# A change to a kernel

A Trainium2 kernel in raw Bass. Each change is traced through the code before it is run; then its result is given, and at the end why.

## The inputs

From the reference program:

~~~python
D_MODEL = 1024
BATCH = 1
SEQ = 1024
DEPTH = 1
D_MIX = D_MODEL
A_GROUPS = 8
A_GROUP_DIM = 64
A_WIDTH = A_GROUPS * A_GROUP_DIM
A_CONV = 3
DN_HEADS = 4
DN_HEAD_DIM = 128
DN_WIDTH = DN_HEADS * DN_HEAD_DIM
DN_CONV = 4
CHUNK = 64
D_FF = 2816
FF_CONV = 3
P_IN = 3 * A_WIDTH + 4 * DN_WIDTH + 2 * DN_HEADS
N_MOD = 6
EPS = 1e-6
kernel_name = "hybrid_shortconv_gdn_convffn_adaln"
_drawn_inputs = setup_inputs
def setup_inputs(seed: int = 0) -> dict:
    key = jax.random.key(seed)
    ks = jax.random.split(key, 20)
    f32 = jnp.float32
    def nrm(k, shape, s):
        return jax.random.normal(k, shape, f32) * s
    def gain(k, shape):
        return 1.0 + 0.02 * jax.random.normal(k, shape, f32)
    dt = jnp.exp(jax.random.uniform(ks[10], (DEPTH, DN_HEADS), f32, math.log(1e-3), math.log(1e-1)))
    return {
        'x': nrm(ks[0], (BATCH, SEQ, D_MODEL), 1.0),
        'c': nrm(ks[1], (BATCH, D_MODEL), 1.0),
        'ada_w': nrm(ks[2], (DEPTH, D_MODEL, N_MOD * D_MODEL), 0.5 * D_MODEL ** -0.5),
        'ada_b': nrm(ks[3], (DEPTH, N_MOD * D_MODEL), 0.02),
        'norm1_w': gain(ks[4], (DEPTH, D_MODEL)),
        'w_in': nrm(ks[5], (DEPTH, D_MODEL, P_IN), D_MODEL ** -0.5),
        'conv_a_w': nrm(ks[6], (DEPTH, A_CONV, A_WIDTH), A_CONV ** -0.5),
        'norm_a_w': gain(ks[7], (DEPTH, A_WIDTH)),
        'conv_qkv_w': nrm(ks[8], (DEPTH, DN_CONV, 3 * DN_WIDTH), DN_CONV ** -0.5),
        'a_log': jnp.log(jax.random.uniform(ks[9], (DEPTH, DN_HEADS), f32, 1.0, 16.0)),
        'dt_bias': dt + jnp.log(-jnp.expm1(-dt)),
        'norm_dn_w': gain(ks[11], (DEPTH, DN_HEAD_DIM)),
        'w_out': nrm(ks[12], (DEPTH, D_MIX, D_MODEL), D_MIX ** -0.5),
        'norm2_w': gain(ks[13], (DEPTH, D_MODEL)),
        'w_up': nrm(ks[14], (DEPTH, D_MODEL, 2 * D_FF), D_MODEL ** -0.5),
        'conv_ff_w': nrm(ks[15], (DEPTH, FF_CONV, 2 * D_FF), FF_CONV ** -0.5),
        'w_down': nrm(ks[16], (DEPTH, D_FF, D_MODEL), D_FF ** -0.5),
        'norm_f_w': gain(ks[17], (D_MODEL,)),
    }
def setup_inputs(seed=0):
    import zlib
    import numpy as np
    out = dict(_drawn_inputs(seed))
    spreads = {}
    factors = {'norm1_w': 6.676,
     'norm_a_w': 8.0,
     'a_log': 3.026,
     'norm_dn_w': 8.0,
     'norm2_w': 8.0,
     'norm_f_w': 2.887}
    for name, (base, spread) in spreads.items():
        noise = np.random.default_rng([zlib.crc32(name.encode()), seed]).standard_normal(out[name].shape)
        drawn = base * np.exp(spread * noise) if base else spread * noise
        out[name] = __import__('jax').numpy.asarray(drawn.astype(out[name].dtype))
    for name, factor in factors.items():
        out[name] = (out[name] * factor).astype(out[name].dtype)
    return out
~~~

## The kernel

This version passes the check below. Parts that the changes do not touch are left out, as marked.

~~~python
import math
from contextlib import ExitStack
import concourse.bass as bass
from concourse import mybir
F32 = mybir.dt.float32
F32R = mybir.dt.float32r
ALU = mybir.AluOpType
ACT = mybir.ActivationFunctionType
AX_X = mybir.AxisListType.X
P = 128
KIB = 1024
BANK = 512
def ds(start, n):
    return bass.ds(start, n)
def build_program(nc, x, c, ada_w, ada_b, norm1_w, w_in, conv_a_w, norm_a_w, conv_qkv_w, a_log,
                  dt_bias, norm_dn_w, w_out, norm2_w, w_up, conv_ff_w, w_down, norm_f_w, out):
    L, D = x.shape[1], x.shape[2]
# ... lines 18 to 20 left out
    NH = a_log.shape[1]
    KT = D // P
    TT = L // P
    AT = AW // P
# ... lines 25 to 27 left out
    GROUP = 64
    LEVELS = 7
    assert (L, D, AT, NH, DNW) == (1024, 1024, 4, 4, NH * P) and FT % 2 == 0
    ctx = ExitStack()
    with ctx:
        base = 16512 + 64
        def sb(name, offset, shape, dt=F32):
            return nc.alloc_sbuf_tensor_at(name, [P] + shape, dt, offset=offset)
        o_h = base
        o_q, o_k, o_v, o_z = (base + (64 + 16 * n) * KIB for n in range(4))
        o_a = base + 128 * KIB
        o_w = base + 144 * KIB
        o_c = base + 200 * KIB
        h = sb("h", o_h, [TT, 2, KT, P], F32R)
        q_t = sb("q_t", o_q, [NH, L])
        k_t = sb("k_t", o_k, [NH, L])
        v_t = sb("v_t", o_v, [NH, L])
        z_t = sb("z_t", o_z, [NH, L])
        a_t = sb("a_t", o_a, [AT, L])
        cursor = [o_c]
        def small(name, shape, dt=F32):
            n = 4 * math.prod(shape)
            t = sb(name, cursor[0], shape, dt)
            cursor[0] += (n + 31) // 32 * 32
            assert cursor[0] <= 229344, cursor
            return t
        ident = small("ident", [P])
# ... lines 55 to 60 stand in the diff
        NC_ROWS = 2 * 2 * FT
        col_a = small("col_a", [NA_ROWS])
        col_b = small("col_b", [NB_ROWS])
        col_c = small("col_c", [NC_ROWS])
        mod = small("mod", [NMOD * KT])
        c_act = small("c_act", [KT])
        scale1 = small("scale1", [KT])
        scale2 = small("scale2", [KT])
# ... lines 69 to 81 left out
        tmp_g = sb("tmp_g", o_w + 52 * KIB + 4 * LEVELS * P, [TT, NH])
        tmp_m = sb("tmp_m", o_w + 52 * KIB + 4 * LEVELS * P + 128, [TT, NH])
# ... lines 84 to 86 left out
        rows_a = sb("rows_a", o_w + 24 * KIB, [P])
        rows_b = sb("rows_b", o_w + 24 * KIB + 512, [P])
        rows_c = sb("rows_c", o_w + 24 * KIB + 1024, [P])
        ada_first = [sb(f"ada_first{n}", o, [KT, BANK]) for n, o in enumerate((o_q, o_k, o_v, o_a))]
        ba_rows = sb("ba_rows", o_q + 8 * KIB, [L])
        x_lo4 = sb("x_lo4", o_z, [4, D])
        x_hi4 = sb("x_hi4", o_w + 8 * KIB, [4, D])
        squares = sb("squares", o_w + 36 * KIB, [2, D])
        hf = sb("hf", o_w + 36 * KIB, [KT, BANK])
        WSLOTS = 3
        w_split = sb("w_split", o_w, [WSLOTS, 2, KT, P], F32R)
# ... lines 98 to 103 stand in the diff
            shape = [NH, P] if slots is None else [slots, NH, P]
            return sb(name, o_w + 2 * n * KIB, shape)
        kc = dn("kc", 0)
        egb = dn("egb", 1)
        dec = dn("dec", 2)
        pm_a = dn("pm_a", 3)
        pm_b = dn("pm_b", 4)
        lt = dn("lt", 5, 2)
# ... lines 112 to 122 left out
        osq = sb("osq", o_w + 32 * KIB, [2, L])
        h_room = sb("h_room", o_h, [TT, 2, 2, BANK])
        wo_raw_a = h_room[:, 0:AT, :, 1, :]
        diag_a = h_room[:, AT, :, 1, :]
        wo_split = [sb("wo_split_0", o_a, [2, 2, D], F32R), sb("wo_split_2", o_w, [2, 2, D], F32R),
                    sb("wo_split_4", o_w + 16 * KIB, [2, 2, D], F32R), sb("wo_split_6", o_z, [2, 2, D], F32R)]
        wo_raw = sb("wo_raw", o_w + 40 * KIB, [2, D])
        gate_row = sb("gate_row", o_w + 48 * KIB, [D])
        diag = sb("diag", o_w + 52 * KIB, [KT, P])
        x2 = sb("x2", o_k, [TT, D])
        xn2 = sb("xn2", o_a, [2, D])
        hf2 = sb("hf2", o_a + 8 * KIB, [2, KT, P])
        wg_split = sb("wg_split", o_w, [2, KT, P], F32R)
        wu_split = sb("wu_split", o_w + 8 * KIB, [2, KT, P], F32R)
        wd_split = sb("wd_split", o_w + 16 * KIB, [2, 2, D], F32R)
        act_split = sb("act_split", o_q, [2, 2, L], F32R)
        wg_raw = sb("wg_raw", o_w + 32 * KIB, [KT, P])
        wu_raw = sb("wu_raw", o_w + 36 * KIB, [KT, P])
        wd_raw = sb("wd_raw", o_w + 40 * KIB, [D])
        gate2_row = sb("gate2_row", o_w + 44 * KIB, [D])
        cg = sb("cg", o_z, [L])
        cu = sb("cu", o_z + 4 * KIB, [L])
        normf_row = sb("normf_row", o_z + 8 * KIB, [D])
        ps = ctx.enter_context(nc.psum_tensor("ps", [P, 8, BANK], F32))
        def bank(n, count=1, width=None):
            v = ps[:, n:n + count, :].rearrange("p b n -> p (b n)")
            return v if width is None else v.rearrange("p (q n) -> p q n", n=width)
        def sem(name):
            return ctx.enter_context(nc.semaphore(name))
        def sems(name, count):
            return [sem(f"{name}{n}") for n in range(count)]
        class s:
# ... lines 155 to 191 left out
            dn_r = sem("dn_r")
            dn_egb = sem("dn_egb")
            dn_kg = sem("dn_kg")
            dn_o = sem("dn_o")
            dn_qd = sem("dn_qd")
            ya_hi = sem("ya_hi")
            ya_lo = sem("ya_lo")
            wo_hi = sem("wo_hi")
            yb_hi = sem("yb_hi")
            yb_lo = sem("yb_lo")
            gate_row_ready = sem("gate_row_ready")
            wo_gated = sem("wo_gated")
            wg_hi = sem("wg_hi")
            wu_hi = sem("wu_hi")
            wd_gated = sem("wd_gated")
            wd_hi = sem("wd_hi")
            act_hi = sem("act_hi")
            act_lo = sem("act_lo")
            act_past_wait = sem("act_past_wait")
            norm_inv = sem("norm_inv")
            norm_rstd = sem("norm_rstd")
            norm_ss = sem("norm_ss")
            norm_hf = sem("norm_hf")
            gates_in = sem("gates_in")
            gate_act = sem("gate_act")
# ... lines 217 to 228 stand in the diff
            q_norm = sem("q_norm")
            z_taken = sems("z_taken", 2)
            dn_p_b = sem("dn_p_b")
            dn_gb = sem("dn_gb")
            dn_kt = sem("dn_kt")
            dn_cum = sem("dn_cum")
            dn_a = sem("dn_a")
            dn_rr = sem("dn_rr")
            dn_dec = sem("dn_dec")
            dn_kdec = sem("dn_kdec")
            dn_o_copied = sem("dn_o_copied")
            dn_t1 = sem("dn_t1")
            dn_t1_copied = sem("dn_t1_copied")
            dn_b = sem("dn_b")
            dn_v = sem("dn_v")
            dn_um_copied = sem("dn_um_copied")
            gates_ready = sem("gates_ready")
            gate_mm = sem("gate_mm")
            dn_al = sem("dn_al")
            yb_rs_used = sem("yb_rs_used")
            osq_ready = sem("osq_ready")
            ostat_mm = sem("ostat_mm")
            ostat_ln = sem("ostat_ln")
            ostat_rs = sem("ostat_rs")
            yb_ready = sem("yb_ready")
            out_a_mm = sem("out_a_mm")
            x2_out = sem("x2_out")
# ... lines 256 to 262 left out
            act_ready = sem("act_ready")
            x2_mlp = sem("x2_mlp")
            rows_turned = sem("rows_turned")
            norm_ms = sem("norm_ms")
            norm_xn = sem("norm_xn")
            ada_acc = sem("ada_acc")
            ada_first_mm = sem("ada_first_mm")
            mod_step = sem("mod_step")
# ... lines 271 to 276 stand in the diff
            dn_t_b = sem("dn_t_b")
            dn_kk = sem("dn_kk")
            dn_s = sem("dn_s")
            dn_vn = sem("dn_vn")
            dn_st = sem("dn_st")
            diag_ready = sem("diag_ready")
            out_mm = sem("out_mm")
            norm_step = sem("norm_step")
# ... lines 285 to 306 left out
        TURN_BANKS = 5
        BA_BANK = [7, 0]
        def x_rows(tt):
            return x_lo4[:, tt, :] if tt < TH else x_hi4[:, tt - TH, :]
        def unit(store, part, u):
            half = u // KT
            return store[:, half * TH:(half + 1) * TH, part, u % KT, :]
# ... lines 314 to 320 left out
        T_BANK = [0, 2, 0, 2, 0, 2, 0]
# ... lines 322 to 340 left out
        B_LEVELS = list(range(2, LEVELS))
# ... lines 342 to 349 left out
        def halves(ap, lev):
            b = 1 << lev
            return ap.rearrange("p h (a t n) -> p t (h a) n", t=2, n=b)
        def compact(ap, lev):
            return ap.rearrange("p (a n) -> p a n", n=1 << lev)
        def wo_part(k):
            return wo_split[k // 2][:, k % 2, :, :]
        def wo_raw_of(k):
            if k < AT:
                return wo_raw_a[:, k, :, :]
            return wo_raw[:, k % 2, :].rearrange("p (a n) -> p a n", n=BANK)
        block = ctx.enter_context(nc.Block())
        @block.sync
        def _(sp):
# ... lines 364 to 382 left out
            for n in range(4):
                sp.wait_ge(s.x_in[n], 16)
                sp.dma_start(ada_first[n][:, :, :], ada_v[:, :, n * BANK:(n + 1) * BANK]
# ... lines 386 to 390 left out
            def wait(sem, value):
                sp.wait_ge(sem, value)
                if not isinstance(value, int):
                    sp.sem_inc(s.sp_past_wait, 1)
# ... lines 395 to 427 left out
            for k in range(AT):
                sp.dma_start(wo_raw_of(k), wout_v[:, k, :].rearrange("p (a n) -> p a n", n=BANK)
# ... lines 430 to 434 left out
            for k in range(AT, KT):
                sp.wait_ge(s.wo_lo, k - 1)
                sp.dma_start(wo_raw_of(k), wout_v[:, k, :].rearrange("p (a n) -> p a n", n=BANK)
# ... lines 438 to 460 left out
        def _(pool):
            step = [0]
            def built(ins):
                step[0] += 1
                ins.then_inc(s.const_built, 1)
                pool.wait_ge(s.const_built, step[0])
            built(pool.memset(ident[:, :], 0.0))
            built(pool.affine_select(out=ident[:, :], in_=ident[:, :], compare_op=ALU.not_equal, fill=1.0,
                                     base=0, pattern=[[-1, P]], channel_multiplier=1))
            pool.memset(eps_col[:, :], EPS)
            pool.memset(one_col[:, :], 1.0)
            pool.memset(qscale_col[:, :], math.log(P ** -0.5))
            built(pool.memset(ones[:, :], 1.0))
            built(pool.affine_select(out=causal[:, :], in_=ones[:, :], compare_op=ALU.is_ge, fill=0.0,
                                     base=0, pattern=[[1, P]], channel_multiplier=-1))
            gv = group_ones[:, :].rearrange("p (a n) -> p a n", n=GROUP)
            ov = ones[:, :].rearrange("p (a n) -> p a n", n=GROUP)
            built(pool.affine_select(out=gv, in_=ov, compare_op=ALU.is_ge, fill=0.0,
                                     base=0, pattern=[[-GROUP, P // GROUP], [0, GROUP]], channel_multiplier=1))
            built(pool.affine_select(out=gv, in_=gv, compare_op=ALU.is_ge, fill=0.0,
                                     base=GROUP - 1, pattern=[[GROUP, P // GROUP], [0, GROUP]],
                                     channel_multiplier=-1))
            built(pool.memset(level_mask[:, :, :], 0.0))
            for lev in range(LEVELS):
                b = 1 << lev
                nb = P // (2 * b)
                low = b if lev else 0
                m = level_mask[:, lev, :].rearrange("p (a h n) -> p a h n", h=2, n=b)[:, :, 0 if lev else 1, :]
                built(pool.memset(m, 1.0))
                built(pool.affine_select(out=m, in_=m, compare_op=ALU.is_ge, fill=0.0, base=-low,
                                         pattern=[[-2 * b, nb], [0, b]], channel_multiplier=1))
                built(pool.affine_select(out=m, in_=m, compare_op=ALU.is_ge, fill=0.0, base=low + b - 1,
                                         pattern=[[2 * b, nb], [0, b]], channel_multiplier=-1))
            pool.sem_inc(s.consts_ready, 1)
            def split_lo(w, hi, lo, wait, n, done):
                pool.wait_ge(wait, n)
                pool.tensor_tensor(lo, w, hi.bitcast(F32), ALU.subtract).then_inc(done, 1)
            def proj_lo(pos, j):
                slot = W_SLOT[pos]
                split_lo(w_raw[:, slot, :, :], w_split[:, slot, 0, :, :], w_split[:, slot, 1, :, :],
                         s.w_hi_done, nth(pos, j), s.w_lo_done)
            pool.wait_ge(s.c_act_ready, 1)
            pool.wait_ge(s.ada_first_in[0], 16)
            a = ada_first[0]
            pool.tensor_tensor(a[:, :, :], a[:, :, :], c_act[:, :].unsqueeze(2).to_broadcast([P, KT, BANK]),
# ... lines 506 to 536 left out
            def dn_a(n, slot):
# ... lines 538 to 541 left out
                pool.tensor_tensor(qd[:, slot, :, :], q_t[:, :, ds(n * P, P)], egb[:, :, :],
                                   ALU.mult).then_inc(s.dn_qd, 1)
            def ya_lo(k):
                pool.wait_ge(s.ya_hi, k + 1)
                pool.tensor_tensor(h[:, :, 1, ds(k, 1), :].rearrange("p t a n -> p (a t) n"),
                                   a_t[:, ds(k, 1), :].rearrange("p a (t n) -> p (a t) n", n=P),
                                   h[:, :, 0, ds(k, 1), :].bitcast(F32).rearrange("p t a n -> p (a t) n"),
                                   ALU.subtract).then_inc(s.ya_lo, 1)
            def wo_lo(k):
                split_lo(wo_raw_of(k), wo_part(k)[:, 0, :].rearrange("p (a n) -> p a n", n=BANK),
                         wo_part(k)[:, 1, :].rearrange("p (a n) -> p a n", n=BANK), s.wo_hi, k + 1, s.wo_lo)
            def yb_lo(hd):
                pool.wait_ge(s.yb_hi, hd + 1)
                pool.tensor_tensor(h[:, :, 1, AT + hd, :], q_t[:, hd, :].rearrange("p (t n) -> p t n", n=P),
                                   h[:, :, 0, AT + hd, :].bitcast(F32), ALU.subtract).then_inc(s.yb_lo, 1)
            dn_a(0, 0)
            dn_a(1, 1)
            ya_lo(0)
            pool.wait_ge(s.gate_row_ready, 1)
            for slot in range(2):
                pool.wait_ge(s.wo_raw_in[slot], 16 * AT // 2)
            for k in range(AT):
                pool.tensor_tensor(wo_raw_of(k), wo_raw_of(k), gate_row[:, :].rearrange("p (a n) -> p a n", n=BANK),
                                   ALU.mult).then_inc(s.wo_gated, 1)
            with pool.Fori(0, TT // 2 - 1) as i:
                dn_a(2 * i + 2, 0)
# ... lines 568 to 585 left out
            def act_lo(f, slot):
                pool.wait_ge(s.act_hi, f + 1)
                pool.tensor_tensor(act_split[:, slot, 1, :], cg[:, :], act_split[:, slot, 0, :].bitcast(F32),
                                   ALU.subtract).then_inc(s.act_lo, 1)
# ... lines 590 to 608 left out
        def _(act):
            def wait(sem, value):
                act.wait_ge(sem, value)
                if not isinstance(value, int):
                    act.sem_inc(s.act_past_wait, 1)
            def proj_hi(pos, j, free=None):
# ... lines 615 to 618 left out
                act.activation(w_split[:, slot, 0, :, :], w_raw[:, slot, :, :], ACT.Copy).then_inc(s.w_hi_done, 1)
# ... lines 620 to 625 left out
            for tt in range(TT):
# ... lines 627 to 629 left out
                act.activation(squares[:, tt % 2, :], x_rows(tt), ACT.Square,
# ... lines 631 to 635 left out
            for u in range(UNITS):
                wait(s.norm_hf, u + 1)
                act.activation(unit(h, 0, u), hf_unit(u), ACT.Copy).then_inc(s.norm_hi, 1)
# ... lines 639 to 645 left out
            def tap(dst, src, weights, col, done):
                act.activation(dst, src, ACT.Copy, scale=weights[:, ds(col, 1)]).then_inc(done, 1)
            def inverse_norm(n, scale, bias):
                wait(s.stat_mm, n + 1)
                act.activation(sq[:, :], bank(4, 2), ACT.Ln, bias=eps_col[:, 0:1], scale=scale).then_inc(s.stat_ln, 1)
                wait(s.stat_ln, n + 1)
                if bias is None:
                    act.activation(sq[:, :], sq[:, :], ACT.Exp, scale=-0.5).then_inc(s.stat_rs, 1)
                else:
# ... lines 655 to 660 stand in the diff
                act.activation(flat(a_t, j), bank(T_BANK[AX], 2), ACT.Copy).then_inc(s.ax_taken, 1)
                proj_hi(AB, j)
                wait(s.cx_ready, j + 1)
                tap(flat(a_t, j), cx[:, :], col_a, C_CA + 2 * AT + j, s.conv_tapped)
# ... lines 665 to 671 stand in the diff
                inverse_norm(3 * j, 1.0 / GROUP, None)
                proj_hi(V, j)
                wait(s.conv_step, 11 * j + 5)
# ... lines 675 to 681 stand in the diff
                proj_hi(Z, j)
                wait(s.conv_step, 11 * j + 8)
# ... lines 684 to 690 stand in the diff
                if not last:
                    proj_hi(AX, j + 1)
                wait(s.conv_step, 11 * j + 11)
                act.activation(flat(v_t, j), flat(v_t, j), ACT.Silu).then_inc(s.silu_done, 1)
                wait(s.tile_mm, j * NPOS + 7)
                for half in range(2):
                    act.activation(flat(z_t, j)[:, half * BANK:(half + 1) * BANK], bank(T_BANK[Z] + half),
                                   ACT.Silu).then_inc(s.z_taken[half], 1)
# ... lines 699 to 701 left out
            def dn_vc(n):
                wait_reuse(act, s.dn_r, n)
                act.activation(vc[:, :, :], v_t[:, :, ds(n * P, P)], ACT.Copy).then_inc(s.dn_vc, 1)
            def dn_step(n, slot, a, b, c):
                if a:
                    wait_reuse(act, s.dn_p_b, LB * (n - 1))
                    act.activation(lt[:, slot, :, :], g[:, ds(n, 1), :].rearrange("p a h -> p (a h)").unsqueeze(2)
                                   .to_broadcast([P, NH, P]), ACT.Copy).then_inc(s.dn_gb, 1)
                    wait_reuse(act, s.dn_kt, n)
                    wait_reuse(act, s.dn_kg, n)
                    act.activation(kc[:, :, :], k_t[:, :, ds(n * P, P)], ACT.Copy).then_inc(s.dn_kc, 1)
# ... lines 713 to 716 left out
                if c:
                    act.wait_ge(s.dn_r, n - 1)
                    act.activation(rr[:, :, :], bank(6, 1, P), ACT.Copy).then_inc(s.dn_rr, 1)
# ... lines 720 to 726 left out
                if c:
                    act.wait_ge(s.dn_o, n - 1)
                    act.activation(q_t[:, :, ds((n - 2) * P, P)], bank(7, 1, P), ACT.Copy).then_inc(s.dn_o_copied, 1)
                if a:
                    act.wait_ge(s.dn_t1, n + 1)
                    act.activation(tm[:, slot, :, :], bank(0, 1, P), ACT.Copy).then_inc(s.dn_t1_copied, 1)
                if b:
                    act.wait_ge(s.dn_b, (n - 1) * B_STEPS + 3 * (LB - 1))
                    wait_reuse(act, s.dn_v, n - 1)
                    act.activation(um_done[:, :, 0:P // 2], um[:, 1 - slot, :, 0:P // 2],
                                   ACT.Copy).then_inc(s.dn_um_copied, 1)
            def ya_hi(k):
                act.activation(h[:, :, 0, ds(k, 1), :].rearrange("p t a n -> p (a t) n"),
                               a_t[:, ds(k, 1), :].rearrange("p a (t n) -> p (a t) n", n=P),
                               ACT.Copy).then_inc(s.ya_hi, 1)
            def wo_hi(k):
                wait(s.wo_gated, k + 1)
                act.activation(wo_part(k)[:, 0, :].rearrange("p (a n) -> p a n", n=BANK), wo_raw_of(k),
                               ACT.Copy).then_inc(s.wo_hi, 1)
# ... lines 746 to 748 left out
            wait(s.gates_ready, 1)
# ... lines 750 to 754 left out
            act.activation(gate_row[:, :], bank(6, 2), ACT.Copy).then_inc(s.gate_row_ready, 1)
# ... lines 756 to 774 left out
            for pair in range(NH // 2):
                heads = (2 * pair, 2 * pair + 1)
                for hd in heads:
                    if pair:
                        wait(s.yb_rs_used, hd - 1)
                    act.activation(osq[:, hd % 2, :], q_t[:, hd, :], ACT.Square).then_inc(s.osq_ready, 1)
# ... lines 781 to 788 left out
                for hd in heads:
                    wait(s.yb_ready, hd + 1)
                    act.activation(h[:, :, 0, AT + hd, :], q_t[:, hd, :].rearrange("p (t n) -> p t n", n=P),
                                   ACT.Copy).then_inc(s.yb_hi, 1)
# ... lines 793 to 800 left out
            act.activation(wg_split[:, 0, :, :], wg_raw[:, :, :], ACT.Copy).then_inc(s.wg_hi, 1)
            wait(s.wu_raw_in, 16)
            act.activation(wu_split[:, 0, :, :], wu_raw[:, :, :], ACT.Copy).then_inc(s.wu_hi, 1)
            wait(s.ya_lo, AT)
            for tt in range(TT + 1):
                if tt < TT:
# ... lines 807 to 809 left out
                    act.activation(xn2[:, tt % 2, :], x2[:, tt, :], ACT.Square,
# ... lines 811 to 813 left out
                if tt >= 1:
                    t = tt - 1
                    wait(s.norm_hf, M2 + t + 1)
                    act.activation(h[:, t, 0, :, :], hf2[:, t % 2, :, :], ACT.Copy).then_inc(s.norm_hi, 1)
            wait(s.gate_mm, 2)
            act.activation(gate2_row[:, :], bank(2, 2), ACT.Copy).then_inc(s.gate_row_ready, 1)
            def mlp_pair(i, first, last):
                for u in range(2):
# ... lines 822 to 825 left out
                    if more:
                        wait(s.wg_raw_in, 16 * (f + 2))
                        act.activation(wg_split[:, 0, :, :], wg_raw[:, :, :], ACT.Copy).then_inc(s.wg_hi, 1)
# ... lines 829 to 833 left out
                    act.activation(wd_split[:, u, 0, :], wd_raw[:, :], ACT.Copy).then_inc(s.wd_hi, 1)
                    wait(s.up_tile_mm, f + 1)
                    tap(cu[:, :], bank(2, 2), col_b, C_FF2 + FT + f, s.ff_tapped)
                    if more:
                        wait(s.wu_raw_in, 16 * (f + 2))
                        act.activation(wu_split[:, 0, :, :], wu_raw[:, :, :], ACT.Copy).then_inc(s.wu_hi, 1)
                    wait(s.act_ready, f + 1)
                    act.activation(act_split[:, u, 0, :], cg[:, :], ACT.Copy).then_inc(s.act_hi, 1)
# ... lines 842 to 846 left out
            for tt in range(TT):
# ... lines 848 to 850 left out
                act.activation(cg[:, :], x2[:, tt, :], ACT.Square, accum_out=ss[:, tt:tt + 1]).then_inc(s.norm_ss, 1)
# ... lines 852 to 854 left out
        def _(dve):
# ... lines 856 to 859 left out
            def inverse_ms(tt, count, tiles=1):
                cols = slice(tt, tt + tiles)
                dve.wait_ge(s.norm_ss, count)
                dve.tensor_scalar(var[:, cols], ss[:, cols], 1.0 / D, EPS, ALU.mult,
                                  ALU.add).then_inc(s.norm_ms, tiles)
                dve.wait_ge(s.norm_ms, count)
                dve.reciprocal(var[:, cols], var[:, cols]).then_inc(s.norm_inv, tiles)
# ... lines 867 to 893 left out
            for u in range(UNITS + 2):
# ... lines 895 to 905 left out
                if u >= 2 and u % 2:
                    v = u - 2
                    dve.wait_ge(s.norm_hi, v + 1)
                    dve.tensor_tensor(unit(h, 1, v), hf_unit(v), unit(h, 0, v).bitcast(F32),
                                      ALU.subtract).then_inc(s.norm_lo_odd, 1)
            for half in range(2):
                dve.wait_ge(s.ba_mm, (half + 1) * KT)
                dve.tensor_copy(ba_rows[0:2 * NH, half * BANK:(half + 1) * BANK],
# ... lines 914 to 937 left out
            dve.tensor_scalar(neg_beta[:, :, :], beta[:, :, :], -1.0, None, ALU.mult).then_inc(s.gates_ready, 1)
            def flat(store, j):
                return store[:, ds(j, 1), :].rearrange("p a n -> p (a n)")
            def conv_tap(dst, src, weight, lag, done):
                dve.scalar_tensor_tensor(out=dst[:, lag:L], in0=src[:, 0:L - lag], scalar=weight,
                                         in1=dst[:, lag:L], op0=ALU.mult, op1=ALU.add).then_inc(done, 1)
            def conv4(j, dst, src, kind):
                col = C_QKV + kind * NH + j
                steps = 11 * j + 2 + 3 * kind
                dve.wait_ge(s.conv_tapped, 4 * j + 2 + kind)
                conv_tap(dst, src, col_b[:, ds(col + 2 * 3 * NH, 1)], 1, s.conv_step)
                dve.wait_ge(s.conv_step, steps + 1)
# ... lines 950 to 955 stand in the diff
                dve.tensor_tensor(cx[:, :], bank(T_BANK[AC], 2), flat(a_t, j), ALU.mult).then_inc(s.cx_ready, 1)
                dve.wait_ge(s.conv_tapped, 4 * j + 1)
                conv_tap(flat(a_t, j), cx[:, :], col_a[:, ds(C_CA + AT + j, 1)], 1, s.conv_step)
                dve.wait_ge(s.conv_step, 11 * j + 1)
                conv_tap(flat(a_t, j), cx[:, :], col_a[:, ds(C_CA + j, 1)], 2, s.conv_step)
# ... lines 961 to 974 stand in the diff
                dve.tensor_tensor(mod[:, ds(GT1 + j * 8, 8)], bank(6)[:, 0:8],
                                  col_a[:, ds(C_ADAB + GT1 + j * 8, 8)], ALU.add).then_inc(s.mod_taken, 1)
            with dve.Fori(0, NH) as j:
                proj_round(j)
            dve.wait_ge(s.mod_taken, NH)
            dve.scalar_tensor_tensor(out=scale2[:, :], in0=mod[:, SC2:SC2 + KT], scalar=1.0,
                                     in1=col_a[:, C_N2:C_N2 + KT], op0=ALU.add,
                                     op1=ALU.mult).then_inc(s.mod_step, 1)
# ... lines 983 to 988 left out
            def level(lev, n, index, count, slot, pm, p_bank, t_bank, p_mm, t_mm, sem, steps, part):
                mm_count = n * count + index + 1
                done = n * steps + 3 * index
                if part == "P":
# ... lines 993 to 995 left out
                    dve.tensor_tensor(pm[:, :, :], bank(p_bank, 1, P),
                                      level_mask[:, lev:lev + 1, :].to_broadcast([P, NH, P]),
# ... lines 998 to 1000 left out
                u = halves(um[:, slot, :, :], lev)[:, 1, :, :]
                u_update = compact(bank(t_bank)[:, 2 * P:4 * P], lev)
                if lev < LEVELS - 1:
                    tt = halves(tm[:, slot, :, :], lev)[:, 0, :, :]
                    dve.tensor_tensor(tt, tt, compact(bank(t_bank)[:, 0:2 * P], lev),
                                      ALU.subtract).then_inc(sem, 1)
                    dve.tensor_tensor(u, u, u_update, ALU.subtract).then_inc(sem, 1)
                else:
                    wait_reuse(dve, s.dn_v, n)
                    dve.tensor_tensor(halves(um_done[:, :, :], lev)[:, 1, :, :], u, u_update,
                                      ALU.subtract).then_inc(sem, 1)
# ... lines 1012 to 1015 left out
            def dn_step(n, slot, a, b, c):
# ... lines 1017 to 1021 left out
                if a:
# ... lines 1023 to 1028 left out
                    dve.tensor_tensor(dec[:, :, :], bank(0, 1, P), by_head(gc[:, :]), ALU.subtract).then_inc(s.dn_a, 1)
                    after(A_DIFF)
                    dve.tensor_scalar(dec[:, :, :], dec[:, :, :], 0.0, None, ALU.min).then_inc(s.dn_a, 1)
                    dve.tensor_tensor(kdec[:, :], bank(0, 1, P)[:, :, P - 1], gc[:, :],
                                      ALU.subtract).then_inc(s.dn_a, 1)
# ... lines 1034 to 1055 left out
                if a:
                    after(A_LT)
                    dve.tensor_tensor(pm_a[:, :, :], lt[:, slot, :, :],
                                      level_mask[:, 0:1, :].to_broadcast([P, NH, P]), ALU.mult).then_inc(s.dn_a, 1)
# ... lines 1060 to 1062 left out
                    dve.tensor_tensor(um[:, slot, :, :], all_heads(ident), pm_a[:, :, :],
                                      ALU.subtract).then_inc(s.dn_a, 1)
# ... lines 1065 to 1090 left out
                    if b and index < LB:
                        level_b(n - 1, 1 - slot, index, "T")
                    if a and index - 3 < LA:
                        level_a(n, slot, index - 3, "T")
            def gate_diag(first_col, dst):
                for k in range(KT):
                    dve.tensor_scalar(dst(k), ident[:, :], mod[:, first_col + k:first_col + k + 1], None,
                                      ALU.mult).then_inc(s.diag_ready, 1)
            dve.wait_ge(s.tile_mm, NH * NPOS)
            gate_diag(GT1, lambda k: diag_a[:, k // 4, k % 4 * P:(k % 4 + 1) * P])
            dve.memset(st[:, :, :], 0.0).then_inc(s.dn_st, NH)
            dn_step(0, 0, True, False, False)
            dn_step(1, 1, True, True, False)
            with dve.Fori(0, TT // 2 - 1) as i:
                dn_step(2 * i + 2, 0, True, True, True)
                dn_step(2 * i + 3, 1, True, True, True)
            dn_step(TT, 0, False, True, True)
            dn_step(TT + 1, 1, False, False, True)
            dve.wait_ge(s.dn_o_copied, TT)
            dve.wait_ge(s.dn_st, NH * (TT + 1))
            dve.sem_inc(s.dn_over, 1)
            def gate_w_out(k):
# ... lines 1113 to 1115 left out
            def yb(hd):
                dve.wait_ge(s.ostat_rs, hd + 1)
                dve.scalar_tensor_tensor(out=q_t[:, hd, :], in0=q_t[:, hd, :], scalar=neg_dn_w[:, 0:1],
                                         in1=osq[:, hd % 2, :], op0=ALU.mult, op1=ALU.mult).then_inc(s.yb_rs_used, 1)
                dve.wait_ge(s.yb_rs_used, hd + 1)
                dve.tensor_tensor(q_t[:, hd, :], q_t[:, hd, :], z_t[:, hd, :], ALU.mult).then_inc(s.yb_ready, 1)
            def drain_out(n):
# ... lines 1123 to 1128 left out
                piece = x2[:, tt, half * BANK:(half + 1) * BANK]
# ... lines 1130 to 1169 left out
            def drain_down(i):
                for n in range(2 * TT):
                    tt, half = n // 2, n % 2
                    dve.wait_ge(s.down_tile_mm, i * 2 * TT + n + 1)
                    piece = x2[:, tt, half * BANK:(half + 1) * BANK]
# ... lines 1175 to 1195 left out
            for n in range(2 * TT):
                tt, half = n // 2, n % 2
                dve.wait_ge(s.down_tile_mm, i * 2 * TT + n + 1)
                piece = x2[:, tt, half * BANK:(half + 1) * BANK]
# ... lines 1200 to 1204 left out
        def _(pe):
            def three_pass(dst, pairs, first=True, last=True):
                for n, (a_hi, a_lo, b_hi, b_lo) in enumerate(pairs):
                    pe.matmul(dst, a_hi, b_hi, start=(first and n == 0), stop=False)
                    pe.matmul(dst, a_hi, b_lo, start=False, stop=False)
                    mm = pe.matmul(dst, a_lo, b_hi, start=False, stop=(last and n == len(pairs) - 1))
                return mm
# ... lines 1212 to 1219 left out
            def turn1(u):
# ... lines 1221 to 1225 left out
                for i in range(TH):
                    mm = pe.transpose(bank(2 + u % TURN_BANKS)[:, i * P:(i + 1) * P],
                                      x_rows(half * TH + i)[:, k * P:(k + 1) * P], ident[:, :])
                mm.then_inc(s.norm_turned, 1)
# ... lines 1230 to 1237 left out
            for blk in [4, 5, 6, 7, 0, 1, 2, 3, 8, 9, 10, 11, 12, 13, 14, 15]:
                n, cols = blk // 4, slice(blk % 4 * P, (blk % 4 + 1) * P)
# ... lines 1240 to 1245 left out
                for k in range(KT if n == 1 else 1):
                    mm = pe.matmul(bank(1)[:, blk:blk + 1], ada_first[n][:, k, cols],
                                   c_act[:, k:k + 1] if n == 1 else ones[:, 0:1],
                                   start=(k == 0), stop=(n != 1 or k == KT - 1))
            mm.then_inc(s.ada_first_mm, 1)
# ... lines 1251 to 1256 left out
            for tt in range(TT):
                mm = pe.transpose(bank(BA_BANK[0])[:, tt * 2 * NH:(tt + 1) * 2 * NH],
                                  ba_rows[0:2 * NH, tt * P:(tt + 1) * P], ident[0:2 * NH, 0:2 * NH])
            mm.then_inc(s.ba_turned, 1)
            def turn2(tt):
# ... lines 1262 to 1264 left out
                for k in range(KT):
                    mm = pe.transpose(bank(4 + 2 * (tt % 2), 2, P)[:, k, :],
                                      xn2[:, tt % 2, k * P:(k + 1) * P], ident[:, :])
                mm.then_inc(s.norm_turned, 1)
            def proj_tile(pos, j, free):
                slot = W_SLOT[pos]
                pe.wait_ge(s.w_lo_done, nth(pos, j))
                for half in range(2):
                    pe.wait_ge(*free[half])
                    mm = three_pass(bank(T_BANK[pos] + half),
                                    [(w_split[:, slot, 0, k, :], w_split[:, slot, 1, k, :],
                                      h_half(0, k, half), h_half(1, k, half)) for k in range(KT)])
                mm.then_inc(s.tile_mm, 1)
            def statistic(n, weights):
# ... lines 1279 to 1286 stand in the diff
                pe.wait_ge(s.mod_taken, j)
                for b in range(8):
                    mm = pe.matmul(bank(6)[:, b:b + 1], ada_columns_of(b), ones[:, 0:1], start=True, stop=True)
                mm.then_inc(s.ada_mm, 1)
            def proj_round(j):
                proj_tile(AX, j, [(s.z_taken[0], j), (s.z_taken[1], j)])
# ... lines 1293 to 1303 stand in the diff
            pe.wait_ge(s.norm_lo_odd, UNITS // 2)
            with pe.Fori(0, NH) as j:
                proj_round(j)
            def heads(dst, a, b, done=None, n=1):
                for hd in range(NH):
                    mm = pe.matmul(dst[:, hd, :], a[:, hd, :], b[:, hd, :], start=True, stop=True)
                if done is not None:
                    mm.then_inc(done, n)
            def level_p(lt_, tm_, p_bank, done):
                heads(bank(p_bank, 1, P), lt_, tm_, done)
            def level_t(lev, um_, pm, t_bank, done):
                first = lambda ap: ap.rearrange("p (a t n) -> p t a n", t=2, n=1 << lev)[:, 0, :, :]
                second = lambda ap: ap.rearrange("p (a t n) -> p t a n", t=2, n=1 << lev)[:, 1, :, :]
                half = P // 2
                dst = bank(t_bank)
                if lev < LEVELS - 1:
# ... lines 1320 to 1322 left out
                for hd in range(NH):
                    mm = pe.matmul(dst[:, 2 * P + hd * half:2 * P + (hd + 1) * half], pm[:, hd, :],
                                   second(um_[:, hd, :]), start=True, stop=True)
                mm.then_inc(done, 1)
# ... lines 1327 to 1347 left out
            def dn_step(n, slot, a, b, c):
                if a:
                    pe.wait_ge(s.dn_gb, n + 1)
                    wait_reuse(pe, s.dn_t1_copied, n)
                    for hd in range(NH):
                        mm = pe.matmul(bank(0, 1, P)[:, hd, :], lt[:, slot, hd, :], causal[:, :], start=True, stop=True)
                    mm.then_inc(s.dn_cum, 1)
                if b:
                    level_b(n - 1, 1 - slot, 0, "P")
                if c:
# ... lines 1358 to 1360 left out
                    for hd in range(NH):
                        pe.matmul(bank(6, 1, P)[:, hd, :], vc[:, hd, :], ident[:, :], start=True, stop=False)
                        mm = pe.matmul(bank(6, 1, P)[:, hd, :], kg[:, slot, hd, :], st[:, hd, :],
                                       start=False, stop=True)
                    mm.then_inc(s.dn_r, 1)
# ... lines 1366 to 1379 left out
                if a:
                    wait_reuse(pe, s.dn_a, n * A_STEPS)
                    heads(bank(2, 1, P), kc, q_t[:, :, ds(n * P, P)])
                if b:
                    level_b(n - 1, 1 - slot, 1, "T")
                if a:
                    for hd in range(NH):
                        mm = pe.transpose(bank(3, 1, P)[:, hd, :], kc[:, hd, :], ident[:, :])
                    mm.then_inc(s.dn_kt, 1)
                if c:
                    pe.wait_ge(s.dn_vn, n - 1)
                    pe.wait_ge(s.dn_qd, n - 1)
                    for hd in range(NH):
                        pe.matmul(bank(7, 1, P)[:, hd, :], st[:, hd, :], qd[:, slot, hd, :], start=True, stop=False)
                        mm = pe.matmul(bank(7, 1, P)[:, hd, :], vn[:, hd, :], att[:, slot, hd, :],
                                       start=False, stop=True)
                    mm.then_inc(s.dn_o, 1)
# ... lines 1397 to 1404 left out
                if a:
                    pe.wait_ge(s.dn_a, n * A_STEPS + A_UM)
                    for hd in range(NH):
                        mm = pe.transpose(bank(0, 1, P)[:, hd, :], um[:, slot, hd, :], ident[:, :])
                    mm.then_inc(s.dn_t1, 1)
# ... lines 1410 to 1418 left out
            def gate_row_mm(n, diags, first_bank):
                pe.wait_ge(s.diag_ready, KT * n)
                for half in range(2):
                    mm = pe.matmul(bank(first_bank + half), ones[:, :], diags[half], start=True, stop=True)
                mm.then_inc(s.gate_mm, 1)
# ... lines 1424 to 1435 left out
            def out_tile(n):
# ... lines 1437 to 1449 left out
                cols = slice(half * BANK, (half + 1) * BANK)
                mm = three_pass(dst, [(h[:, tt, 0, k, :], h[:, tt, 1, k, :], wo_part(k)[:, 0, cols],
                                       wo_part(k)[:, 1, cols]) for k in range(4 * group, 4 * group + 4)])
                mm.then_inc(s.out_mm, 1)
            def out_stat(hd):
# ... lines 1455 to 1457 left out
                for half in range(2):
                    mm = pe.matmul(bank(4 + 2 * (hd % 2) + half), ones[:, :],
                                   osq[:, hd % 2, half * BANK:(half + 1) * BANK], start=True, stop=True)
                mm.then_inc(s.ostat_mm, 1)
# ... lines 1462 to 1467 left out
            pe.sem_inc(s.out_a_mm, 1)
            def wide_tile(w, first_bank, frees, mm_done, token_halves=(0, 1)):
                for half in token_halves:
                    for sem, value in frees[half]:
                        pe.wait_ge(sem, value)
                    mm = three_pass(bank(first_bank + half),
                                    [(w[:, 0, k, :], w[:, 1, k, :], h_half(0, k, half), h_half(1, k, half))
                                     for k in range(KT)])
                if token_halves[-1] == 1:
                    mm.then_inc(mm_done, 1)
# ... lines 1478 to 1490 left out
            def down_tile(n, dst, us):
                toks = slice(n // 2 * P, (n // 2 + 1) * P)
                cols = slice(n % 2 * BANK, (n % 2 + 1) * BANK)
                return three_pass(dst, [(act_split[:, u, 0, toks], act_split[:, u, 1, toks],
                                         wd_split[:, u, 0, cols], wd_split[:, u, 1, cols]) for u in us],
# ... lines 1496 to 1561 left out
~~~

## The check

Each version is built for the chip and then run in the instruction-level simulator with its race detector on. The run must end, and the outputs must be finite and agree with the reference within bounds. A version can fail by a data race, a semaphore race, a deadlock, NaN or inf, wrong values, a read of memory that it has not written, or a refusal by the build. The simulator fills memory that was never written with NaN and refuses most reads of bytes that still belong to an earlier tile. The race detector takes semaphore waits and drains, with what follows from them, as order. Queue order serves between TensorE's matmuls and transposes, except in the row-tile case below; on another engine it does not order a compute instruction's write after an earlier compute instruction's read, whatever the distance. It also counts as data races, when nothing orders them, two engines on one PSUM bank and 32-partition quadrant, reads included; two matmuls from different row tiles of one tiling mode into one bank and quadrant; and two Pool instructions in which different Q7 cores both read or both write the same 16 partitions, the cores being counted from each operand's start partition. A wait on an engine's compute instruction covers its earlier compute instructions. Most reads of SBUF or PSUM bytes last written under another tensor's name are refused, padding included.

## Change 1, to the kernel above

~~~diff
--- before.py
+++ after.py
@@ -55,6 +55,8 @@
         ones = small("ones", [P])
         causal = small("causal", [P])
         group_ones = small("group_ones", [P])
+        ones_r = sb("ones_r", cursor[0] - 3 * 4 * P, [P], F32R)
+        group_ones_r = sb("group_ones_r", cursor[0] - 4 * P, [P], F32R)
         level_mask = sb("level_mask", o_w + 52 * KIB, [LEVELS, P])
         NA_ROWS = KT * 3 + NMOD * KT + AT + 1 + 3 * AT
         NB_ROWS = 4 * 3 * NH + 2 * FT
@@ -98,6 +100,8 @@
         w_raw = sb("w_raw", o_w + 24 * KIB, [WSLOTS, KT, P])
         cx = sb("cx", o_w + 36 * KIB, [L])
         sq = sb("sq", o_w + 40 * KIB, [L])
+        sq_hi = sb("sq_hi", o_w + 36 * KIB, [L], F32R)
+        sq_lo = sb("sq_lo", o_w + 40 * KIB, [L], F32R)
         ada_raw = sb("ada_raw", o_w + 44 * KIB, [2, KT, P])
         ada_sum = small("ada_sum", [6, P])
         def dn(name, n, slots=None):
@@ -217,12 +221,13 @@
             stat_mm = sem("stat_mm")
             stat_ln = sem("stat_ln")
             stat_rs = sem("stat_rs")
+            sq_raw = sem("sq_raw")
+            sq_hi_done = sem("sq_hi_done")
             ax_taken = sem("ax_taken")
             cx_ready = sem("cx_ready")
             conv_tapped = sem("conv_tapped")
             ya_raw = sem("ya_raw")
             k_norm = sem("k_norm")
-            sq_ready = sem("sq_ready")
             conv_step = sem("conv_step")
             silu_done = sem("silu_done")
             ya_norm = sem("ya_norm")
@@ -271,6 +276,7 @@
             ba_rows_ready = sem("ba_rows_ready")
             ba_turned = sem("ba_turned")
             gate_step = sem("gate_step")
+            sq_ready = sem("sq_ready")
             mod_taken = sem("mod_taken")
             dn_p_a = sem("dn_p_a")
             dn_t_a = sem("dn_t_a")
@@ -655,6 +661,10 @@
                     act.activation(sq[:, :], sq[:, :], ACT.Exp, scale=-0.5, bias=bias[:, 0:1]).then_inc(s.stat_rs, 1)
             def flat(store, j):
                 return store[:, ds(j, 1), :].rearrange("p a n -> p (a n)")
+            def squares_of(store, j, n):
+                act.activation(sq[:, :], flat(store, j), ACT.Square).then_inc(s.sq_raw, 1)
+                wait(s.sq_raw, 3 * j + n + 1)
+                act.activation(sq_hi[:, :], sq[:, :], ACT.Copy).then_inc(s.sq_hi_done, 1)
             def proj_round(j, last):
                 proj_hi(AC, j, j * NPOS)
                 wait(s.tile_mm, j * NPOS + 1)
@@ -665,7 +675,7 @@
                 proj_hi(Q, j)
                 wait(s.ya_raw, j + 1)
                 wait(s.k_norm, j)
-                act.activation(sq[:, :], flat(a_t, j), ACT.Square).then_inc(s.sq_ready, 1)
+                squares_of(a_t, j, 0)
                 proj_hi(K, j, j * NPOS + 2)
                 wait(s.tile_mm, j * NPOS + 4)
                 tap(flat(q_t, j), bank(T_BANK[Q], 2), col_b, C_QKV + 3 * 3 * NH + j, s.conv_tapped)
@@ -675,7 +685,7 @@
                 act.activation(flat(q_t, j), flat(q_t, j), ACT.Silu).then_inc(s.silu_done, 1)
                 wait(s.silu_done, 3 * j + 1)
                 wait(s.ya_norm, j + 1)
-                act.activation(sq[:, :], flat(q_t, j), ACT.Square).then_inc(s.sq_ready, 1)
+                squares_of(q_t, j, 1)
                 wait(s.tile_mm, j * NPOS + 5)
                 tap(flat(k_t, j), bank(T_BANK[K], 2), col_b, C_QKV + 3 * 3 * NH + NH + j, s.conv_tapped)
                 inverse_norm(3 * j + 1, 1.0, qscale_col)
@@ -684,7 +694,7 @@
                 act.activation(flat(k_t, j), flat(k_t, j), ACT.Silu).then_inc(s.silu_done, 1)
                 wait(s.silu_done, 3 * j + 2)
                 wait(s.q_norm, j + 1)
-                act.activation(sq[:, :], flat(k_t, j), ACT.Square).then_inc(s.sq_ready, 1)
+                squares_of(k_t, j, 2)
                 wait(s.tile_mm, j * NPOS + 6)
                 tap(flat(v_t, j), bank(T_BANK[V], 2), col_b, C_QKV + 3 * 3 * NH + 2 * NH + j, s.conv_tapped)
                 inverse_norm(3 * j + 2, 1.0, None)
@@ -950,6 +960,10 @@
                 conv_tap(dst, src, col_b[:, ds(col + 3 * NH, 1)], 2, s.conv_step)
                 dve.wait_ge(s.conv_step, steps + 2)
                 conv_tap(dst, src, col_b[:, ds(col, 1)], 3, s.conv_step)
+            def squares_lo(n):
+                dve.wait_ge(s.sq_hi_done, n + 1)
+                dve.tensor_tensor(sq_lo[:, :], sq[:, :], sq_hi[:, :].bitcast(F32),
+                                  ALU.subtract).then_inc(s.sq_ready, 1)
             def proj_round(j):
                 dve.wait_ge(s.ax_taken, j + 1)
                 dve.wait_ge(s.tile_mm, j * NPOS + 2)
@@ -961,14 +975,17 @@
                 dve.wait_ge(s.conv_step, 11 * j + 2)
                 dve.wait_ge(s.tile_mm, j * NPOS + 3)
                 dve.tensor_tensor(flat(a_t, j), bank(T_BANK[AB], 2), flat(a_t, j), ALU.mult).then_inc(s.ya_raw, 1)
+                squares_lo(3 * j)
                 conv4(j, flat(q_t, j), bank(T_BANK[Q], 2), 0)
                 dve.wait_ge(s.stat_rs, 3 * j + 1)
                 dve.scalar_tensor_tensor(out=flat(a_t, j), in0=flat(a_t, j), scalar=col_a[:, ds(C_NA + j, 1)],
                                          in1=sq[:, :], op0=ALU.mult, op1=ALU.mult).then_inc(s.ya_norm, 1)
                 conv4(j, flat(k_t, j), bank(T_BANK[K], 2), 1)
+                squares_lo(3 * j + 1)
                 dve.wait_ge(s.stat_rs, 3 * j + 2)
                 dve.tensor_tensor(flat(q_t, j), flat(q_t, j), sq[:, :], ALU.mult).then_inc(s.q_norm, 1)
                 conv4(j, flat(v_t, j), bank(T_BANK[V], 2), 2)
+                squares_lo(3 * j + 2)
                 dve.wait_ge(s.stat_rs, 3 * j + 3)
                 dve.tensor_tensor(flat(k_t, j), flat(k_t, j), sq[:, :], ALU.mult).then_inc(s.k_norm, 1)
                 dve.wait_ge(s.ada_mm, j + 1)
@@ -1279,8 +1296,9 @@
                 pe.wait_ge(s.sq_ready, n + 1)
                 pe.wait_ge(s.stat_ln, n)
                 for half in range(2):
-                    mm = pe.matmul(bank(4 + half), weights[:, :], sq[:, half * BANK:(half + 1) * BANK],
-                                   start=True, stop=True)
+                    cols = slice(half * BANK, (half + 1) * BANK)
+                    pe.matmul(bank(4 + half), weights[:, :], sq_hi[:, cols], start=True, stop=False)
+                    mm = pe.matmul(bank(4 + half), weights[:, :], sq_lo[:, cols], start=False, stop=True)
                 mm.then_inc(s.stat_mm, 1)
             def ada_columns(j):
                 pe.wait_ge(s.ada_summed, 8 * (j + 1))
@@ -1293,11 +1311,11 @@
                 proj_tile(AC, j, [(s.conv_step, 11 * j)] * 2)
                 proj_tile(AB, j, [(s.ax_taken, j + 1)] * 2)
                 proj_tile(Q, j, [(s.cx_ready, j + 1)] * 2)
-                statistic(3 * j, group_ones)
+                statistic(3 * j, group_ones_r)
                 proj_tile(K, j, [(s.ya_raw, j + 1)] * 2)
-                statistic(3 * j + 1, ones)
+                statistic(3 * j + 1, ones_r)
                 proj_tile(V, j, [(s.conv_step, 11 * j + 5)] * 2)
-                statistic(3 * j + 2, ones)
+                statistic(3 * j + 2, ones_r)
                 proj_tile(Z, j, [(s.conv_step, 11 * j + 8)] * 2)
                 ada_columns(j)
             pe.wait_ge(s.norm_lo, LO2)
~~~

### Trace

1. The hunks, in order.
- `ones_r` and `group_ones_r`: new F32R tensors at `cursor[0] - 3 * 4 * P` and `cursor[0] - 4 * P`.
- `sq_hi` at `o_w + 36 * KIB` (the place of `cx`) and `sq_lo` at `o_w + 40 * KIB` (the place of `sq`), both F32R, shape `[L]`.
- Semaphores `sq_raw` and `sq_hi_done` are added; `sq_ready` leaves this group.
- `sq_ready` is declared again further down.
- ScalarE `squares_of`: Square into `sq`, wait on `sq_raw`, Copy into `sq_hi`, increment `sq_hi_done`.
- Three hunks replace the Square of `a_t`, `q_t`, `k_t` by `squares_of` with n = 0, 1, 2.
- VectorE `squares_lo`: `sq_lo = sq - sq_hi`, increments `sq_ready`.
- Three calls of `squares_lo`, with 3j, 3j+1, 3j+2.
- `statistic`: two accumulating matmuls per half into banks 4 and 5, from `sq_hi` and `sq_lo`.
- `proj_round` on TensorE passes `group_ones_r` and `ones_r` as weights.

2. Addresses of the new constants. `small` advances the cursor by 4·128 = 512 bytes for each `[P]` tensor. After `ones`, `causal` and `group_ones` the cursor stands 1536 bytes past the start of `ones`. `3 * 4 * P` is 1536, so `ones_r` lies exactly on `ones`; `4 * P` is 512, so `group_ones_r` lies exactly on `group_ones`. Both offsets are multiples of 4, and the cursor does not move, so no space is added.

3. Who writes those bytes, and under which name? The Pool block writes `built(pool.memset(ones[:, :], 1.0))` and the two `affine_select` calls with `out=gv`, where `gv = group_ones[:, :].rearrange(...)`. The diff adds no write to `ones_r` or `group_ones_r`, and the names are new, so the omitted unchanged lines cannot hold one. The first read is `statistic(3 * j, group_ones_r)` at j = 0, as `weights[:, :]` of `pe.matmul(bank(4 + half), weights[:, :], sq_hi[:, cols], ...)`. Those 512 bytes per partition were last written as `group_ones`. The check refuses most reads of bytes last written under another tensor's name, and this read occurs on every schedule once `statistic(0, ...)` is reached. `ones_r` has the same defect at `statistic(1, ones_r)`.

4. Is `statistic(0, ...)` reached without a hang? Round j = 0. ScalarE passes `wait(s.ya_raw, 1)` and `wait(s.k_norm, 0)`, squares, and brings `sq_raw` to 1; `wait(s.sq_raw, 1)` passes and the Copy brings `sq_hi_done` to 1. VectorE calls `squares_lo(0)` directly after the instruction that increments `ya_raw`, waits for `sq_hi_done` ≥ 1 and brings `sq_ready` to 1. TensorE waits `sq_ready` ≥ 1 and `stat_ln` ≥ 0. The chain has no cycle, so the matmul of step 3 is issued.

5. Is the new write to `sq_hi` ordered after the readers of `cx`? `cx` is read by ScalarE's `tap(flat(a_t, j), cx[:, :], ...)` and by two VectorE `conv_tap` calls. VectorE waited `conv_tapped` ≥ 4j+1 before its taps, then `conv_step` ≥ 11j+2 before the instruction that increments `ya_raw`. ScalarE's `wait(s.ya_raw, j + 1)` therefore follows all three reads. The read of `sq` by the Copy is ordered by `sq_raw`, whose targets run 1, 2, 3 at j = 0, 4, 5, 6 at j = 1 and 10, 11, 12 at j = 3, one per Square.

6. Names in `squares_lo(0)`. It reads `sq` (written by the Square as `sq`) and `sq_hi` (written by the Copy as `sq_hi`; the bitcast is a view of the same tensor). It writes `sq_lo` over the bytes of `sq`, in one instruction, with identical element positions. ScalarE's Copy read of `sq` is finished, by `sq_hi_done`. All operands are SBUF, start at partition 0 and are 4 bytes wide. After it the bytes carry the name `sq_lo`, which is the name `statistic` reads.

7. Return to the name `sq`. `inverse_norm(n)` waits `stat_mm` ≥ n+1 and writes `sq` whole with Ln; the increment sits on the last matmul, and the Trainium skill, "PSUM — Partial Sum Buffer", states that matmuls start and complete in program order. The reads of `sq_lo` are thus over, and later reads of `sq` by Exp and VectorE find their own name. The next Square waits on `ya_norm`, `q_norm` or `k_norm`, each incremented by the VectorE reader of `sq`.

8. Later writes to `sq_hi`. In `squares_of(q_t, j, 1)` the Copy overwrites what `statistic(3j)` read. ScalarE has already passed `wait(s.stat_mm, 3j+1)` in `inverse_norm(3 * j, ...)`, which precedes it in the round; the same holds for n = 2 through `inverse_norm(3 * j + 1, ...)`. VectorE's read in `squares_lo` precedes `sq_ready`, hence `stat_mm`.

9. The next round's `cx` write against TensorE's read of `sq_hi`. VectorE ends round j with `dve.wait_ge(s.stat_rs, 3 * j + 3)`, which follows Exp, Ln and `stat_mm` ≥ 3j+3. Its write of `cx` in round j+1 comes after that wait, for j = 0 through 2; `cx` is written whole before it is read again.

10. Placement of `squares_lo(3j+1)` and `squares_lo(3j+2)`. VectorE runs `conv4` for K first, needing `conv_tapped` ≥ 4j+3 from the K tap. ScalarE issues `squares_of(q_t, j, 1)` after `ya_norm` ≥ j+1, which VectorE has raised before that `conv4`, then the K tap after `tile_mm` ≥ 7j+5. TensorE issues `proj_tile(K)` before `statistic(3j+1)`. So `sq_hi_done` reaches 3j+2 without needing `sq_ready`. For n = 2, the Square needs `q_norm` ≥ j+1, raised before `conv4` for V, and `proj_tile(V)` precedes `statistic(3j+2)`. All three semaphores end at 12, each with one incrementing engine. `sq_ready` is now raised by VectorE, and a wait on it also follows ScalarE's Square through `sq_hi_done`.

11. The matmul group. Half 0 uses bank 4, half 1 bank 5, 512 columns each; `start=True` opens each bank and the second matmul adds. Both operands are F32R, as in `three_pass`. Ln's read of banks 4 and 5 is guarded by `pe.wait_ge(s.stat_ln, n)`. The weights are 0 and 1, and hi plus lo restores the square, so the values would hold. The Trainium skill does not say whether the build demands that an F32R operand be produced as F32R; no verdict rests on that.

12. Weighing. Steps 4 to 11 close the new waits, the reuse of `cx` and `sq`, and the PSUM group. Step 3 stays open: `group_ones_r` and `ones_r` are never written under their own names. The first matmul of `statistic(0, group_ones_r)` should be refused as a read of bytes last written as `group_ones`, on every schedule, before `ones_r` is met. The forecast is a failure by a read of another tensor's data.

Verdict before the run: it reads memory that it has not written, or goes out of bounds (chance of passing: 5 in 100).

### Result

The version read memory that it had not written, or went out of bounds.

~~~text
RuntimeError: Attempt to read data for sbuf tensor group_ones_r_60 (id: 17) accessed memory that's potentially conflicting with
  - group_ones_58 (line 35, 
~~~

## Trying a fix

Step 3 already found this fault: the message refuses `group_ones_r_60` because its bytes conflict with `group_ones_58`, and it is cut after that. `ones_r` has the same slip. A repair can give each matrix one tensor, written as F32R; views as F32 serve the other readers without new space.

~~~diff
--- before.py
+++ after.py
@@ -53,9 +53,9 @@
             return t
         ident = small("ident", [P])
-        ones = small("ones", [P])
+        ones_r = small("ones_r", [P], F32R)
         causal = small("causal", [P])
-        group_ones = small("group_ones", [P])
-        ones_r = sb("ones_r", cursor[0] - 3 * 4 * P, [P], F32R)
-        group_ones_r = sb("group_ones_r", cursor[0] - 4 * P, [P], F32R)
+        group_ones_r = small("group_ones_r", [P], F32R)
+        ones = ones_r[:, :].bitcast(F32)
+        group_ones = group_ones_r[:, :].bitcast(F32)
         level_mask = sb("level_mask", o_w + 52 * KIB, [LEVELS, P])
         NA_ROWS = KT * 3 + NMOD * KT + AT + 1 + 3 * AT
@@ -478,4 +478,5 @@
             pool.memset(qscale_col[:, :], math.log(P ** -0.5))
             built(pool.memset(ones[:, :], 1.0))
+            built(pool.tensor_tensor(ones_r[:, :], ones[:, :], ones[:, :], ALU.mult))
             built(pool.affine_select(out=causal[:, :], in_=ones[:, :], compare_op=ALU.is_ge, fill=0.0,
                                      base=0, pattern=[[1, P]], channel_multiplier=-1))
@@ -487,4 +488,5 @@
                                      base=GROUP - 1, pattern=[[GROUP, P // GROUP], [0, GROUP]],
                                      channel_multiplier=-1))
+            built(pool.tensor_tensor(group_ones_r[:, :], group_ones[:, :], group_ones[:, :], ALU.mult))
             built(pool.memset(level_mask[:, :, :], 0.0))
             for lev in range(LEVELS):
~~~

Every write and read of the two matrices now goes through one tensor each, so no name conflict remains, and the cursor total is unchanged. The two Pool multiplications keep 0 and 1 exact, leave an F32R instruction as last writer, and are waited for before `consts_ready`. Remaining risks are a left-out use of `ones` that a view cannot serve, a build rule on F32R producers, and a fault hidden behind the first refusal. A pass is likely. Chance of passing: 80 in 100.

The patched version was refused by the build.

~~~text
DOES NOT COMPILE: [INTERNAL_ERROR] [NCC_INLA001] Unhandled exception with message: === BIR verification failed ===
Reason: Instruction output is consumed by FP32r matmult I-3500 but is not rounded to FP32r
Instruction: I-458
Opcode: TensorScalarAffineSelect
Instruction Source: (TensorScalarAffineSelect: I-458)Source Kernel "kernel:"File "kernel.py",line 485
Output index: 0
Argument AP:
Access Pattern: [[128,128],[1,128]]
Offset: 0
Memory Location: {group_ones_r_58}@SB<0,222912>(128x512)#Internal DebugInfo: <group_ones_r_58||[128, 128]>
~~~

### A second try, on top of the first

The name conflict of the first try is not reported; the build refuses the version earlier, so the patch fell short. I-458, a `TensorScalarAffineSelect` into `group_ones_r_58`, is not rounded to FP32r, although matmult I-3500 consumes that tensor. The selects write through the F32 view `gv`, and the later F32R multiplication over the same bytes does not excuse them. The `memset` through the F32 view `ones` writes `ones_r` too; the message does not name it. A repair must leave each F32R tensor one writer, with F32R output, and build the F32 values elsewhere. Rows 0 and 1 of `level_mask` serve: the Pool block clears that tensor only after these steps, each `built` waits, and no space is added. F32 reads through the views can stay.

~~~diff
--- before.py
+++ after.py
@@ -477,9 +477,9 @@
             pool.memset(one_col[:, :], 1.0)
             pool.memset(qscale_col[:, :], math.log(P ** -0.5))
-            built(pool.memset(ones[:, :], 1.0))
-            built(pool.tensor_tensor(ones_r[:, :], ones[:, :], ones[:, :], ALU.mult))
+            built(pool.memset(level_mask[:, 0, :], 1.0))
+            built(pool.tensor_tensor(ones_r[:, :], level_mask[:, 0, :], level_mask[:, 0, :], ALU.mult))
             built(pool.affine_select(out=causal[:, :], in_=ones[:, :], compare_op=ALU.is_ge, fill=0.0,
                                      base=0, pattern=[[1, P]], channel_multiplier=-1))
-            gv = group_ones[:, :].rearrange("p (a n) -> p a n", n=GROUP)
+            gv = level_mask[:, 1, :].rearrange("p (a n) -> p a n", n=GROUP)
             ov = ones[:, :].rearrange("p (a n) -> p a n", n=GROUP)
             built(pool.affine_select(out=gv, in_=ov, compare_op=ALU.is_ge, fill=0.0,
@@ -488,5 +488,5 @@
                                      base=GROUP - 1, pattern=[[GROUP, P // GROUP], [0, GROUP]],
                                      channel_multiplier=-1))
-            built(pool.tensor_tensor(group_ones_r[:, :], group_ones[:, :], group_ones[:, :], ALU.mult))
+            built(pool.tensor_tensor(group_ones_r[:, :], level_mask[:, 1, :], level_mask[:, 1, :], ALU.mult))
             built(pool.memset(level_mask[:, :, :], 0.0))
             for lev in range(LEVELS):
~~~

The only writers of `ones_r` and `group_ones_r` are now Pool multiplications with F32R output, the form that `split_lo` already uses. The staging rows are written and read under the name `level_mask`, and the later full `memset` follows a `built` wait, so the masks come out unchanged. Remaining risks are a left-out use of the views and a fault that the build refusal hid, such as the accuracy or ordering of the statistics. A pass is likely. Chance of passing: 87 in 100.

The patched version passed the check.

The pass confirms one tensor per matrix, F32R copies made from F32 staging rows, and F32 views for the remaining readers; it was not run on a chip. By the code the matrices hold the same 0.0 and 1.0 as in the aliased version, so the patch only satisfies the check and the build, at the price of two more Pool instructions. It takes nothing of the change back. No run tested the two matrices apart, and no message named the `memset`. "A repair must leave each F32R tensor one writer" is too strict: `w_split` has several writers, all with F32R output.

## Why change 1 failed

The rule comes from the check's description: most reads of bytes last written under another tensor's name are refused. Before the change `statistic` read `group_ones` and `ones`, the names under which Pool wrote them, so nothing was refused. By the code the aliased bytes hold the intended 0.0 and 1.0, so this objection is the checker's.

The first try met a second rule, and its source is the build's message: here the output of the select, an instruction that writes an operand of an FP32r matmult, has to be rounded to FP32r. A later F32R write over the same bytes did not excuse the select. The aliased version got past the build and was refused in the run; its `group_ones_r` had no writer under its own name that this rule could name. The patched version builds both matrices as F32 in rows of `level_mask` and writes `ones_r` and `group_ones_r` with F32R output.

On a chip. Only the checker objects to this; by the code and the pages no harm to the result on a chip follows (not run).

The trace in hindsight. Step 3 decided it. Two steps are worded wrongly: in step 10 `sq_hi_done` at 3j+2 does need `sq_ready` at 3j+1, through `statistic(3j)`, `stat_rs` and `ya_norm`, and only the value 3j+2 is not needed; in step 9 the wait on `stat_rs` is not the end of VectorE's round, since the `k_norm` product, the wait on `ada_mm` and the write of `mod` follow it. The order that each step concludes still stands. The offsets 512 and 1536, the `sq_raw` targets up to 12 and the end counts of 12 recount. Step 10 uses 7 for `NPOS`, whose definition is left out, and steps 4 and 10 rest on Pool's part of the round, which is in left-out lines.

The doubt of step 11 is settled: the build does demand F32R output from a select that writes such an operand, and it refused the first try for that. The slip on `ones_r` was not reached in the first run; the patched version does not have it. No hunk of the two tries touches `squares_of`, `squares_lo` or `statistic`, so its pass agrees with steps 5 to 11, in the simulator only.

To carry over. When a change declares a second tensor at the offset of an existing one to read it under another dtype, find, for each read, the instruction that last wrote those bytes. If it wrote them under another name than the read uses, the check refuses most such reads even where the values are right. If the new dtype is F32R and a matmul reads it, see too that its writers have F32R output.
